# A change to a kernel

A Trainium2 kernel in raw Bass for eight cores. Each change is traced through the code before it is run; then its result is given, and at the end why.

## The inputs

From the reference program:

~~~python
D_MODEL = 1024
BATCH = 1
SEQ = 1024
DEPTH = 2
N_MIXERS = 2
N_FNET = (DEPTH + 1) // 2
N_RWKV = DEPTH // 2
FNET_GROUPS = 4
FNET_GROUP_DIM = D_MODEL // FNET_GROUPS
HEAD_DIM = 64
N_HEADS = D_MODEL // HEAD_DIM
N_DIR = 2
R_DECAY = max(32, int(round(1.8 * D_MODEL ** 0.5 / 32)) * 32)
R_AAA = max(32, int(round(1.8 * D_MODEL ** 0.5 / 32)) * 32)
R_GATE = max(32, int(round(0.6 * D_MODEL ** 0.8 / 32)) * 32)
D_FF = 256 * ((8 * D_MODEL // 3 + 255) // 256)
CONV_WIDTH = 3
RMS_EPS = 1e-6
GN_EPS = 64e-5
L2_EPS = 1e-12
kernel_name = 'hybrid_fnet_rwkv7_encoder'
_drawn_inputs = setup_inputs
def setup_inputs(seed: int = 0) -> dict:
    key = jax.random.key(seed)
    ks = iter(jax.random.split(key, 32))
    nrm = lambda shape, scale: jax.random.normal(next(ks), shape, jnp.float32) * scale
    uni = lambda shape, lo, hi: jax.random.uniform(next(ks), shape, jnp.float32, lo, hi)
    d = D_MODEL
    return {
        'x': nrm((BATCH, SEQ, d), 1.0),
        'norm_mix_g': 1.0 + nrm((DEPTH, d), 0.05),
        'norm_ffn_g': 1.0 + nrm((DEPTH, d), 0.05),
        'norm_final_g': 1.0 + nrm((d,), 0.05),
        'fnet_w_o': nrm((N_FNET, d, d), d ** -0.5),
        'fnet_b_o': nrm((N_FNET, d), 0.01),
        'rwkv_mu': uni((N_RWKV, 2, 6, d), 0.0, 0.5),
        'rwkv_w_rkv': nrm((N_RWKV, 3, d, d), d ** -0.5),
        'rwkv_w0': uni((N_RWKV, N_DIR, d), -6.0, -1.0),
        'rwkv_w1': nrm((N_RWKV, N_DIR, d, R_DECAY), d ** -0.5),
        'rwkv_w2': nrm((N_RWKV, N_DIR, R_DECAY, d), 0.1 * R_DECAY ** -0.5),
        'rwkv_a0': nrm((N_RWKV, N_DIR, d), 0.1),
        'rwkv_a1': nrm((N_RWKV, N_DIR, d, R_AAA), d ** -0.5),
        'rwkv_a2': nrm((N_RWKV, N_DIR, R_AAA, d), R_AAA ** -0.5),
        'rwkv_g1': nrm((N_RWKV, d, R_GATE), d ** -0.5),
        'rwkv_g2': nrm((N_RWKV, R_GATE, d), R_GATE ** -0.5),
        'rwkv_k_k': 0.85 + nrm((N_RWKV, d), 0.05),
        'rwkv_k_a': 1.0 + nrm((N_RWKV, d), 0.05),
        'rwkv_r_k': nrm((N_RWKV, N_HEADS, HEAD_DIM), 0.1),
        'rwkv_ln_w': 1.0 + nrm((N_RWKV, d), 0.05),
        'rwkv_ln_b': nrm((N_RWKV, d), 0.01),
        'rwkv_w_o': nrm((N_RWKV, d, d), d ** -0.5),
        'ffn_w_in': nrm((DEPTH, d, 2 * D_FF), d ** -0.5),
        'ffn_conv_w': nrm((DEPTH, CONV_WIDTH, 2 * D_FF), CONV_WIDTH ** -0.5),
        'ffn_conv_b': nrm((DEPTH, 2 * D_FF), 0.01),
        'ffn_w_out': nrm((DEPTH, D_FF, d), D_FF ** -0.5),
    }
def setup_inputs(seed=0):
    import zlib
    import numpy as np
    out = dict(_drawn_inputs(seed))
    spreads = {}
    factors = {'fnet_b_o': 4.031,
     'rwkv_w1': 8.0,
     'rwkv_w2': 8.0,
     'rwkv_a0': 3.952,
     'rwkv_ln_w': 2.882,
     'rwkv_ln_b': 21.933,
     'ffn_conv_b': 5.827}
    for name, (base, spread) in spreads.items():
        noise = np.random.default_rng([zlib.crc32(name.encode()), seed]).standard_normal(out[name].shape)
        drawn = base * np.exp(spread * noise) if base else spread * noise
        out[name] = jnp.asarray(drawn.astype(out[name].dtype))
    for name, factor in factors.items():
        out[name] = (out[name] * factor).astype(out[name].dtype)
    return out
~~~

## The kernel

This version passes the check below. Parts that the changes do not touch are left out, as marked.

~~~python
from contextlib import ExitStack
import numpy as np
import concourse.bass as bass
from concourse import mybir
F32 = mybir.dt.float32
F32R = mybir.dt.float32r
I32 = mybir.dt.int32
ALU = mybir.AluOpType
ACT = mybir.ActivationFunctionType
AX = mybir.AxisListType
P = 128
D = 1024
S = 1024
KT = D // P
HALF = 512
GROUPS = 4
# ... lines 17 to 22 left out
HD = 64
NZ = 2
CH = 64
NCH = S // CH
# ... lines 27 to 52 left out
    def sb(self, name, shape, dt=F32):
        return self.stack.enter_context(self.nc.sbuf_tensor(f"{self.stage}_{name}", shape, dt))
    def ps(self, name, shape, dt=F32):
# ... lines 56 to 58 left out
def after(eng, sem, count):
    if not (isinstance(count, int) and count <= 0):
        eng.wait_ge(sem, count)
# ... lines 62 to 68 left out
    for dst, src in ahead:
        sp.dma_start(dst, src).then_inc(done, 16)
    sp.wait_ge(done, 16 * len(ahead))
def identity(pool, idn, done, count):
    pool.memset(idn[:, :], 0.0).then_inc(done, 1)
    pool.wait_ge(done, count + 1)
    pool.affine_select(out=idn[:, :], in_=idn[:, :], compare_op=ALU.not_equal, fill=1.0, base=0, pattern=[[-1, P]],
                       channel_multiplier=1).then_inc(done, 1)
# ... lines 77 to 94 left out
def fnet(nc, sems, io, h, x_hi, x_lo, rstd, ahead):
# ... lines 96 to 107 left out
    te, to = ([h[:, 2 * u + i, :].rearrange("p (g d) -> p g d", g=GROUPS) for u in range(2)] for i in range(2))
# ... lines 109 to 116 left out
    with Buffers(nc, "fn", sems) as b:
# ... lines 118 to 140 left out
        ps = b.ps("ps", [P, 8, HALF])
# ... lines 142 to 156 left out
        with nc.Block() as block:
# ... lines 158 to 221 left out
            def _(act):
# ... lines 223 to 260 left out
                def spread(n):
                    u = n % 2
                    act.wait_ge(s["wf"], 2 * n + 2)
                    after(act, s["pe_n"], n - 1)
                    act.copy(w_hi[u], wf[u]).then_inc(s["w_hi"], 1)
# ... lines 266 to 418 left out
            def _(pe):
# ... lines 420 to 478 left out
                small = ps[:, 7, 0:2 * GROUPS].rearrange("p (g n) -> p g n", g=GROUPS)
# ... lines 480 to 483 left out
                small = ps[:, 7, 2 * GROUPS:2 * GROUPS + 2]
# ... lines 485 to 832 left out
def mix_project(nc, sems, old_sems, put_sems, io, scr, fetch, kall, h, rstd, w_hi, w_lo, w, gain, mu, pick, spare):
# ... lines 834 to 840 left out
    with Buffers(nc, "mp", sems) as b:
# ... lines 842 to 854 left out
        ps = b.ps("ps", [P, 8, HALF])
# ... lines 856 to 899 left out
        left, turns, stored = {}, {}, {}
# ... lines 901 to 1136 left out
OWN = CH * 2
BLOCKS = S // OWN
NPOS = NCH - OWN // CH
# ... lines 1140 to 1142 left out
def states(nc, sems, old_sems, put_sems, s_first, io, scr, fetch, keys, first, k_o, hn_o, wide_h, v_o, hid_o, r_o, g_o, early_tile, pc_o,
           edge):
    NB, LEN = CH // 16, NPOS * CH
    NTB = LEN // P
    BP = 2 * NB * NPOS
    HL, HH = slice(0, HD), slice(HD, P)
    half = (HL, HH)
    NPAIR = NPOS // 2
# ... lines 1151 to 1164 left out
    with Buffers(nc, "st", sems) as b:
# ... lines 1166 to 1169 left out
        kk, sq, inv, sg, ag, ep = (once[:, int(bounds[n]):int(bounds[n + 1])] for n in range(6))
# ... lines 1171 to 1195 left out
        LF, DI = ([early_tile[:, n * LEN:(n + 1) * LEN].rearrange("p (n t) -> p n t", t=CH), b.sb(f"{name}1", [P, NPOS, CH])]
# ... lines 1197 to 1202 left out
        M, Y2, Y0 = (mid_[:, n * LEN:(n + 1) * LEN].rearrange("p (n t) -> p n t", t=CH) for n in range(3))
        BT = b.sb("BT", [P, NPOS, HD])
        sub, tri, prod = (b.sb(n, [BP, 16, 16]) for n in ("sub", "tri", "prod"))
# ... lines 1206 to 1223 left out
        pm = b.ps("pm", [P, 2, 8, CH])
# ... lines 1225 to 1280 left out
        MEM_FIRST, MEM_DONE = 7, 33
# ... lines 1282 to 1319 left out
        with nc.Block() as block:
            @block.sync
            def _(sp):
# ... lines 1323 to 1329 left out
                def load_receptance(n):
# ... lines 1331 to 1334 left out
                    for tile_, dst, k, c in pieces(n):
                        src = io["w_rkv"][0, k.start * P:k.stop * P, tile_ * P + c.start:tile_ * P + c.stop]
                        sp.dma_start(dst, src.rearrange("(k p) n -> p k n", p=P)).then_inc(s_w0[tile_], 16)
                def send_blocks(t):
                    q = t % 2
                    sp.wait_ge(s["gd"], taken["L", t, 1][1])
                    for hh in range(2):
                        for k in range(NB):
                            p0 = HD * hh + 16 * k
# ... lines 1344 to 1349 left out
                def return_blocks(t):
# ... lines 1351 to 1356 left out
                    for hh in range(2):
                        for k in range(NB):
                            p0 = HD * hh + 16 * k
# ... lines 1360 to 1390 left out
            def _(pool):
                done = [0]
                def ordered(make):
                    after(pool, s["mem"], done[0])
                    make().then_inc(s["mem"], 1)
                    done[0] += 1
# ... lines 1397 to 1401 left out
                ordered(lambda: pool.affine_select(out=idn[:, :], in_=idn[:, :], compare_op=ALU.not_equal, fill=1.0, base=0,
                                                   pattern=[[-1, P]], channel_multiplier=1))
# ... lines 1404 to 1411 left out
                ordered(lambda: pool.affine_select(out=tri[:, :, :], in_=tri[:, :, :], compare_op=ALU.not_equal, fill=1.0,
                                                   base=0, pattern=[[-1, 16], [1, 16]], channel_multiplier=0))
                for hh in range(2):
                    eye = one[half[hh], hh, :]
                    ordered(lambda eye=eye: pool.affine_select(out=eye, in_=eye, compare_op=ALU.not_equal, fill=1.0, base=0,
                                                               pattern=[[-1, HD]], channel_multiplier=1))
                    up, lw = upper[half[hh], :], lower[half[hh], :]
                    of = off[half[hh], :].rearrange("p (a b) -> p a b", b=16)
                    ordered(lambda up=up: pool.affine_select(out=up, in_=up, compare_op=ALU.is_ge, fill=0.0, base=-1,
                                                             pattern=[[1, CH]], channel_multiplier=-1))
                    ordered(lambda lw=lw: pool.affine_select(out=lw, in_=lw, compare_op=ALU.is_ge, fill=0.0, base=-1,
                                                             pattern=[[-1, CH]], channel_multiplier=1))
                    ordered(lambda of=of: pool.affine_select(out=of, in_=of, compare_op=ALU.is_ge, fill=0.0, base=-1,
                                                             pattern=[[16, NB], [0, 16]], channel_multiplier=-1))
# ... lines 1426 to 1430 left out
                ordered(lambda: pool.affine_select(out=flip[:, :], in_=flip[:, :], compare_op=ALU.not_equal, fill=1.0, base=1 - P,
                                                   pattern=[[1, P]], channel_multiplier=1))
# ... lines 1433 to 1446 left out
                def values(t):
# ... lines 1448 to 1452 left out
                    src = scr["vrow"][0:LEN, t * P:(t + 1) * P].rearrange("(n s) (h i) -> s n h i", s=CH, h=2)
# ... lines 1454 to 1490 left out
            def _(act):
# ... lines 1492 to 1564 left out
                def own_keys():
                    act.wait_ge(s_own_key, 16 * EDGE)
                    tail = kg[:, EDGE - 1, :].rearrange("p (k t) -> p k t", t=CH)
                    for dst, k0, k1 in ((k_o, 0, KT), (hid_o, KT, KT + 2)):
                        for c, src in edges(kg, 1, k0, k1):
                            act.copy(dst[:, :, c], src).then_inc(s["own"], 1)
                        act.copy(dst[:, :, WIN - 1:WIN], tail[:, k0:k1, CH - 1:CH]).then_inc(s["own"], 1)
                def body(i, early, mid, late, linked):
                    t = i + 2
                    def steps(*places):
                        for n in places if linked else ():
                            carry(i - 1, n)
                            if i == KT and n == 12:
                                act.wait_ge(s["gate"], 1)
                                for dst, src in taken_out(g_o, g_bank):
                                    act.copy(dst, src).then_inc(s["end"], 1)
                    if i == -1:
                        act.wait_ge(s["mem"], MEM_DONE)
# ... lines 1583 to 1609 left out
                    if early:
                        act.wait_ge(s["dve"], V_N * t + V_NORM)
                        after(act, s["dve"], V_N * (t - 1) + V_K)
                        act.copy(inv[:, :].rearrange("p (k h d) -> p k h d", h=2, d=HD),
                                 norm[:, :, :].unsqueeze(3).to_broadcast([P, NTB, 2, HD])).then_inc(s["act"], 1)
# ... lines 1615 to 1658 left out
            def _(dve):
# ... lines 1660 to 1671 left out
                dve.wait_ge(s["mem"], MEM_FIRST)
# ... lines 1673 to 1677 left out
                def take(kind, t, g):
                    at = place[kind, t, g]
                    dve.wait_ge(s["gram"], at + 1)
                    src = pg[:, at % 2, 0:NPAIR, :]
                    if kind == "L":
                        after(dve, s["merge"], M_N * (t - 2) + m_place["M", 1] + 1)
                        dve.tensor_tensor(pairs(LF[t % 2][:, :, :])[:, :, g, :], src,
                                          upper[:, :].unsqueeze(1).to_broadcast([P, NPAIR, CH]), ALU.mult).then_inc(s["gd"], 1)
                    else:
                        after(dve, s["merge"], M_N * t)
                        dve.tensor_tensor(slots(AR)[:, :, 1 + g, :], src,
                                          lower[:, :].unsqueeze(1).to_broadcast([P, NPAIR, CH]), ALU.mult).then_inc(s["gd"], 1)
                def substitute(t, rows):
                    if 1 in rows:
                        dve.wait_ge(s["rd"], 16 * t + 16)
                        after(dve, s["iw"], 16 * t)
                    for r in rows:
                        after(dve, s["sub"], 30 * t + 2 * (r - 1))
                        dve.tensor_tensor(prod[:, 0:r, 0:r], tri[:, 0:r, 0:r].rearrange("p s j -> p j s"),
                                          sub[:, 0:r, r:r + 1].rearrange("p s o -> p o s").to_broadcast([BP, r, r]),
                                          ALU.mult).then_inc(s["sub"], 1)
                        dve.wait_ge(s["sub"], 30 * t + 2 * r - 1)
                        dve.tensor_reduce(tri[:, r, 0:r], prod[:, 0:r, 0:r], AX.X, ALU.add).then_inc(s["sub"], 1)
                    if 15 in rows:
                        dve.wait_ge(s["sub"], 30 * t + 30)
                        dve.sem_inc(s["inv"], 1)
                def add(kind, dst, i, g):
                    at = m_place[kind, g]
                    dve.wait_ge(s["merge"], M_N * i + at + 1)
                    dve.tensor_tensor(dst[:, UNITS[g], :], pm[:, at % 2, 0:size(UNITS[g]), :], Y0[:, UNITS[g], :],
                                      ALU.add).then_inc(s["md"], 1)
                def operator(i, n):
                    g, odd = n // 2, n % 2
                    at = m_place["O", n]
                    dve.wait_ge(s["merge"], M_N * i + at + 1)
                    after(dve, s["link"], NPOS * (i - 1))
                    shape = [P, size(PAIRED[g]), 2, HD]
                    dve.tensor_tensor(ops[i % 2][:, odd::2, :, :][:, PAIRED[g]], pairs(pm[:, at % 2, 0:size(UNITS[g]), :]),
                                      one[:, :, :].unsqueeze(1).to_broadcast(shape), ALU.add).then_inc(s["md"], 1)
# ... lines 1717 to 1755 left out
                def own_inputs():
# ... lines 1757 to 1761 left out
                    for c, src in edges(hg, 2, 0, KT):
                        dve.tensor_copy(wide_h[:, :, c], src).then_inc(s["wide"], 1)
# ... lines 1764 to 1799 left out
                def own_bk(z, some=range(4)):
# ... lines 1801 to 1803 left out
                    dve.wait_ge(s["merge"], M_N * (KT - 1))
                    for n in some:
                        f, src, hh = 2 + n // 2, (ag_o[z], sg_o[z])[n // 2], n % 2
# ... lines 1807 to 1822 left out
                def own_edges():
# ... lines 1824 to 1829 left out
                    dve.wait_ge(s["we"], NZ)
# ... lines 1831 to 1849 left out
                def body(i, early, mid, late, linked):
# ... lines 1851 to 1854 left out
                    if i == -1:
                        dve.wait_ge(s["mem"], MEM_DONE)
# ... lines 1857 to 1904 left out
            def _(pe):
                pe.wait_ge(s["mem"], MEM_FIRST)
# ... lines 1907 to 1918 left out
                def within(kind, t, g):
# ... lines 1920 to 1933 left out
                    mm.then_inc(s["gram"], 1)
                def merge(t, *kinds):
                    lf, di, x = LF[t % 2], DI[t % 2], abk[t % 2]
                    factors = {"M": (lf, di), "Y0": (di, BT), "Y1": (M, Y0), "Y2": (M, Y1), "Y3": (M, Y2)}
                    needs = {"M": (), "Y0": (), "Y1": ("M", "Y0"), "Y2": ("Y1",), "Y3": ("Y2",), "O": ("Y3",)}
                    for at, (kind, g) in enumerate(merges):
                        if kind not in kinds:
                            continue
                        gg = g // 2 if kind == "O" else g
                        sem, value = m_taken[merges[at - 2]]
                        after(pe, s[sem], per_tile[sem] * (t if at >= 2 else t - 1) + value if at >= 2 or t else 0)
                        for need in needs[kind]:
                            sem, value = m_taken[need, gg]
                            pe.wait_ge(s[sem], per_tile[sem] * t + value)
                        if kind == "M":
                            pe.wait_ge(s["f"], t + 1)
                            pe.wait_ge(s["ir"], 128 * t + 128)
                        if kind == "Y0":
                            pe.wait_ge(s["ga"], taken["B", t, 1][1])
                        if kind == "O":
                            pe.wait_ge(s["gd"], taken["R", t, 1][1])
                        for n in range(size(UNITS[gg])):
                            j = UNITS[gg].start + n
                            if kind == "O":
                                h = half[g % 2]
                                for a in range(2):
                                    pe.matmul(pm[half[a], at % 2, n, :], AR[h, j, a, :], Y3[h, j, :], start=n == 0, stop=False)
                                continue
                            for h in half:
                                mm = pe.matmul(pm[h, at % 2, n, :], factors[kind][0][h, j, :], factors[kind][1][h, j, :],
                                               start=True, stop=True)
                        for j in range(UNITS[gg].start, UNITS[gg].stop) if kind == "O" else ():
                            hh, c = j % 2, j - j % 2 + g % 2
                            mm = pe.matmul(pm[half[1 - hh], at % 2, j - UNITS[gg].start, :], x[:, 2, c, :], one[:, hh, :], start=False,
                                           stop=j + 2 >= UNITS[gg].stop)
                        mm.then_inc(s["merge"], 1)
# ... lines 1970 to 1986 left out
                def own_hidden():
                    pe.wait_ge(s["v"], 3)
                    pe.wait_ge(s["mem"], MEM_DONE)
# ... lines 1990 to 2011 left out
                def own_norm():
                    pe.wait_ge(s["mem"], MEM_DONE)
# ... lines 2014 to 2054 left out
                def body(i, early, mid, late, linked):
                    t = i + 2
                    left = iter(range(NPOS))
# ... lines 2058 to 2151 left out
def own_output(nc, sems, io, y_o, before, last, edge, bonus, g_o, h_o, h2, n2, ahead):
    (ask, step_in, br, kv) = edge
    HL, HH = slice(0, HD), slice(HD, P)
    with Buffers(nc, "oo", sems) as b:
# ... lines 2156 to 2166 left out
        pm = b.ps("pm", [P, KT, 256])
# ... lines 2168 to 2185 left out
        with nc.Block() as block:
# ... lines 2187 to 2230 left out
            def _(act):
# ... lines 2232 to 2235 left out
                act.activation(sd[:, :, :], pm[:, :, 0:WIN], ACT.Sqrt, bias=eps[:, 0:1]).then_inc(s_a, 1)
# ... lines 2237 to 2275 left out
def own_feed_forward(nc, sems, io, out, out_stored, h2, n2, w, wo, c, gain):
    RW = FF_RING
    in_view = io["ffn_in"][1].rearrange("(k p) n -> p k n", p=P)
    with Buffers(nc, "of", sems) as b:
# ... lines 2280 to 2304 left out
        with nc.Block() as block:
# ... lines 2306 to 2319 left out
            def _(pool):
# ... lines 2321 to 2323 left out
                pool.affine_select(out=idn[:, :], in_=idn[:, :], compare_op=ALU.not_equal, fill=1.0, base=0,
                                   pattern=[[-1, P]], channel_multiplier=1).then_inc(s_mem, 1)
# ... lines 2326 to 2357 left out
            def _(act):
                def spread(i):
                    after(act, s_wo[i % RW], 16 * (i // RW))
                    after(act, s_dn, i - 1)
                    act.copy(wo_hi[i % 2][:, :, :], wo[i % RW][:, :, :]).then_inc(s_whi, 1)
# ... lines 2363 to 2419 left out
                    f = slice(hf * HALF, (hf + 1) * HALF)
                    dve.scalar_tensor_tensor(y[:, f], dn[:, hf, :], stat[:, 2:3], gain[:, f], ALU.mult, ALU.mult).then_inc(s_n, 1)
                dve.wait_ge(s_n, 3)
                dve.sem_inc(s_n, 1)
def recurrence(nc, sems, old_sems, s_first, scr, pc, first, St, spare, G, BK, ask, y_o, before):
    NP = NZ * KT
    NCH = OWN // CH
    NB = CH // 16
    G, BK = ([t[:, n] for n in range(OWN // CH)] for t in (G, BK))
    with Buffers(nc, "wkv", sems) as b:
        SV = [b.sb(f"SV{i}", [P, NP, 2, HD]) for i in range(2)]
# ... lines 2431 to 2445 stand in the diff
        off = b.sb("off", [P, CH])
        pg = b.ps("pg", [P, 2, 4, P])
        pm = b.ps("pm", [P, 2, 8, CH])
        pq = b.ps("pq", [P, 2, 8, CH])
# ... lines 2450 to 2464 stand in the diff
                def load(n, q):
                    after(sp, s["pe_x"], 2 * n - 2)
                    after(sp, s["pe_y"], 2 * n - 2)
                    after(sp, s["pe_s"], 2 * n - 2)
                    after(sp, s["tr"], 4 * n - 4)
                    for hh in range(2):
# ... lines 2471 to 2504 stand in the diff
                def ordered(make):
                    after(pool, s["mem"], done[0])
                    make().then_inc(s["mem"], 1)
                    done[0] += 1
                ordered(lambda: pool.memset(mask[:, :, :], 1.0))
                for hh in range(2):
                    for f in range(2):
                        mk = mask[HD * hh:HD * hh + HD, f, :]
                        ordered(lambda mk=mk, f=f: pool.affine_select(
                            out=mk, in_=mk, compare_op=ALU.is_ge, fill=0.0, base=f - 1, pattern=[[1, CH]],
                            channel_multiplier=-1))
# ... lines 2516 to 2532 stand in the diff
                        ordered(lambda hh=hh, q=q: pool.memset(LR[q][other[hh], :, 1 + hh, :], 0.0))
                pool.wait_ge(s["mem"], MEM_DONE)
                for n in range(NCH):
                    q = n % 2
                    pool.wait_ge(s[f"vt{q}"], 64 * (n // 2) + 64)
                    for hh in range(2):
                        after(pool, s["vc"], 2 * n + hh)
                        pool.tensor_copy(UV[q][other[hh], :, hh, :], SV[q][other[hh], :, hh, :]).then_inc(s["vc"], 1)
                pool.wait_ge(s["vc"], 2 * NCH)
                for n in range(NCH):
                    pool.wait_ge(s["tri"], 16 * n + 16)
                    after(pool, s["f"], n)
                    after(pool, s["pe_m"], 2 * n)
                    pool.tensor_tensor(F[:, :, :], LR[n % 2][:, :, 0, :], off[:, :].unsqueeze(1).to_broadcast([P, NP, CH]),
# ... lines 2547 to 2549 left out
            def _(pe):
                def gram(n, q):
                    for u in range(4):
                        bank = pairs_of_banks[u % 2]
                        after(pe, s["tri"], 16 * n + 4 * u - 4)
                        for k in range(4):
                            for hh in range(2):
                                mm = pe.matmul(bank[hh][:, k * P:(k + 1) * P], BK[q][half[hh], 4 * u + k, :, :],
                                               G[q][half[hh], 4 * u + k, hh, :, :], start=True, stop=True)
                                if k == 3:
                                    mm.then_inc(s["gram"], 1)
                def turn(n, q):
                    for u, bank in enumerate((py, pm)):
                        after(pe, s["bt"], 4 * n + 2 * u - 2)
                        for k in range(8):
                            for hh in range(2):
                                mm = pe.transpose(bank[:, hh, k, :],
                                                  BK[q][half[hh], 8 * u + k, :, :].rearrange("p f t -> p (f t)"),
                                                  idn[half[hh], half[hh]])
                                if k == 7:
                                    mm.then_inc(s["tr"], 1)
                def small(out, lhs, rhs):
                    for k in range(8):
                        for hh in range(2):
# ... lines 2574 to 2584 stand in the diff
                    after(pe, s["sv"], 4 * n)
                    pe.wait_ge(s["in"], 3)
                    for g in range(2):
                        after(pe, s["sum"], 2 * n + g - 1)
                        for k in range(8):
                            for hh in range(2):
                                j = 8 * g + k
# ... lines 2592 to 2606 stand in the diff
                            for hh in range(2):
                                j = 8 * g + k
                                mm = pe.matmul(pq[half[hh], g, k, :], BT[q][:, j, hh, :], UV[q][:, j, hh, :],
                                               start=True, stop=True)
                        mm.then_inc(s["pe_s"], 1)
                    for g in range(2):
                        after(pe, s["y"], 2 * n + g - 1)
                        pe.wait_ge(s["bt"], 4 * NCH)
                        for k in range(8):
                            j = 8 * g + k
                            for hh in range(2):
                                pe.matmul(py[half[hh], g, k, :], SV[q][:, j, hh, :], G[q][:, j, hh, 1, :], start=True,
                                          stop=False)
                            for hh in range(2):
                                mm = pe.matmul(py[half[hh], g, k, :], UV[q][:, j, hh, :], LR[q][:, j, 1 + hh, :],
                                               start=False, stop=True)
                        mm.then_inc(s["pe_y"], 1)
                for n in range(NCH):
                    gram(n, n % 2)
                    pe.wait_ge(s["mem"], MEM_IDN)
                    turn(n, n % 2)
                pe.wait_ge(s["tri"], 16 * NCH)
                pe.wait_ge(s_first, 16 * NZ)
                for j in range(NP):
                    for h in half:
                        mm = pe.matmul(pg[h, 0, 0, j:j + 1], first[h, j, :], ask[h, j // KT, j % KT:j % KT + 1], start=True,
# ... lines 2633 to 2640 stand in the diff
                def turned(n, q):
                    for g in range(4):
                        hh, j0 = g % 2, 8 * (g // 2)
                        act.wait_ge(s["tr"], 4 * n + g + 1)
                        after(act, s["pe_s"], 2 * n - 2)
                        act.copy(BT[q][:, j0:j0 + 8, hh, :], (py, pm)[g // 2][:, hh, :, :]).then_inc(s["bt"], 1)
                def merged(n):
# ... lines 2648 to 2655 stand in the diff
                        act.wait_ge(s["pe_x"], 2 * n + g + 1)
                        act.copy(X[:, gs, :], pq[:, g, :, :]).then_inc(s["x"], 1)
# ... lines 2658 to 2665 stand in the diff
                        after(act, s["pe_y"], 2 * n)
                        for hh in range(2):
                            act.copy(SV[1 - q][half[hh], gs, hh, :], St[half[hh], gs, :]).then_inc(s["sv"], 1)
                    for g in range(2):
                        gs = slice(8 * g, 8 * g + 8)
                        act.wait_ge(s["pe_y"], 2 * n + g + 1)
                        act.copy(y_o[:, n, gs, :], py[:, g, :, :]).then_inc(s["y"], 1)
                act.wait_ge(s_first, 16 * NZ)
                for hh in range(2):
# ... lines 2675 to 2684 stand in the diff
                def triangles(n, q, some):
                    for g in some:
                        hh, j0 = g % 2, 4 * (g // 2)
                        dve.wait_ge(s["gram"], 8 * n + g + 1)
                        bank = pairs_of_banks[g // 2 % 2][hh]
                        for part, dst in ((other[hh], G[q][other[hh], j0:j0 + 4, hh, :, :]),
                                          (half[hh], LR[q][half[hh], j0:j0 + 4, 0:2 + hh:1 + hh, :])):
                            mk = mask[part, :, :].unsqueeze(1).to_broadcast([HD, 4, 2, CH])
                            dve.tensor_tensor(dst, bank[part, :].rearrange("p (j f t) -> p j f t", f=2, t=CH), mk,
# ... lines 2694 to 2716 stand in the diff
                        after(dve, s["st"], 2 * n + g - 1)
                        dve.tensor_tensor(sum_[:, gs, :], pq[:, g, :, :], St[:, gs, :], ALU.add).then_inc(s["sum"], 1)
                        dve.wait_ge(s["sum"], 2 * n + g + 1)
                        after(dve, s["sv"], 4 * n)
                        decay = pc[:, bass.ds(n, 1), gs].rearrange("p c j -> p (c j)").unsqueeze(2).to_broadcast([P, 8, HD])
                        dve.tensor_tensor(St[:, gs, :], sum_[:, gs, :], decay, ALU.mult).then_inc(s["st"], 1)
                dve.wait_ge(s["mem"], MEM_MASK)
# ... lines 2724 to 2738 stand in the diff
    "fnet_gain": (P, D), "fnet_fold": (D, D), "fnet_nyq": (P, D), "fnet_b": (P, KT),
    "mix_gain": (P, KT), "ffn_gain": (2, P, KT), "final_gain": (P, D),
    "mu": (6, P, KT, 2), "w_rkv": (3, D, D), "w1": (D, NZ * RANK), "w2": (NZ * RANK, D),
    "a1": (D, NZ * RANK), "a2": (NZ * RANK, D), "g1": (D, RG), "g2": (RG, D), "vec": (P, 7, KT), "bias": (P, D),
    "ln": (P, 2, KT), "w_o": (D, D), "ffn_in": (2, D, 2 * DFF), "ffn_out": (2, DFF, D), "ffn_conv": (2, P, 2 * FT, 4),
    "turned": (P, S), "dirs": (P, NPOS * CH), "rows": (P, NPOS * CH), "go_on": (P, NPOS), "pick": (P, BLOCKS),
    "place": (P, 2 * S // P), "gather": (P, G_VALUE + 1), "inside": (P, WIN),
}
WHOLE = ("turned", "place", "gather")
def program(nc, io, out):
    scr = {n: nc.dram_tensor(f"scr_{n}", list(shape), F32, kind="Internal").ap() for n, shape in {
# ... lines 2750 to 2757 stand in the diff
    with ExitStack() as shared:
        out_stored = shared.enter_context(nc.semaphore("out_stored"))
        everywhere = shared.enter_context(nc.sbuf_tensor("everywhere", [P, KT * S + S], F32))
        fetch = shared.enter_context(nc.sbuf_tensor("fetch", [P, G_VALUE + 1], I32))
        h = everywhere[:, 0:KT * S].rearrange("p (k t) -> p k t", k=KT)
        rstd = everywhere[:, KT * S:]
        kall = everywhere[:, 0:NPOS * LINE].rearrange("p (n k t) -> p n k t", k=KT + 2, t=CH)
        first_sems, mix_sems, put_sems, states_sems, later_sems = (Semaphores(nc) for _ in range(5))
        def act_pair(b, name, shape):
            return b.sb(name + "_hi", shape, F32R), b.sb(name + "_lo", shape, F32R)
        with Buffers(nc, "l0", first_sems) as top:
# ... lines 2769 to 2780 left out
            feed_forward(nc, first_sems, "f0", h, rstd, ff_gain, x_hi, x_lo, ff_w, io["ffn_in"][0], io["ffn_out"][0], taps,
                         scr["h"].rearrange("(c p) (k t) -> c p k t", p=P, t=CH), ahead, io["w_rkv"][1],
                         [mix_w[:, 0, :], mix_w[:, 1, :]] + [t[:, :, :].rearrange("p k n -> p (k n)") for t in ff_w])
            mix_project(nc, mix_sems, first_sems, put_sems, io, scr, fetch, kall, h, rstd, x_hi, x_lo, mix_w, mix_gain, mu, pick, ff_w)
        first_sems.free()
        with Buffers(nc, "l1", later_sems) as top:
            first = top.sb("first", [P, NZ * KT, HD])
            k_o = top.sb("k_o", [P, KT, WIN])
            widths = [KT * (WIN + 2), KT * WIN, KT * (WIN + 2), KT * WIN, KT * WIN, 2 * WIN]
            spare = top.sb("own", [P, sum(widths)])
# ... lines 2791 to 2795 left out
            pc = top.sb("pc", [P, OWN // CH, NZ * KT])
            edge = [top.sb(n, [P, NZ, KT] + more) for n, more in (("ask", []), ("step", [2]), ("br", []), ("kv", []))]
            early_tile = top.sb("early", [P, 5 * NPOS * CH])
            s_first = put_sems.make("st_s_first")
            states(nc, states_sems, mix_sems, put_sems, s_first, io, scr, fetch, everywhere, first, k_o, hn_o, wide_h, v_o, hid_o, r_o, g_o,
# ... lines 2801 to 2807 left out
            recurrence(nc, later_sems, states_sems, s_first, scr, pc, first, last, spare[:, widths[0] + widths[1]:], G, BK, edge[0], y_o, before)
# ... lines 2809 to 2859 left out
    for z, on in enumerate((ahead, ~ahead)):
# ... lines 2861 to 2888 left out
def layout(x, norm_mix_g, norm_ffn_g, norm_final_g, fnet_w_o, fnet_b_o, rwkv_mu, rwkv_w_rkv, rwkv_w0, rwkv_w1,
# ... lines 2890 to 2894 left out
    half, last = by_group[:, 0:P], np.zeros((P, D), np.float32)
# ... lines 2896 to 2921 left out
def kernel(**inputs):
# ... lines 2923 to 2933 left out
    for name, shape in INPUTS.items():
        assert maps[0][name].shape == shape, (name, maps[0][name].shape, shape)
        io[name] = nc.dram_tensor(name, list(shape), I32 if name in WHOLE else F32, kind="ExternalInput").ap()
# ... lines 2937 to 2940 left out
~~~

## The check

Each version is built for the chip and then run in the instruction-level simulator with its race detector on. The run must end, and the outputs must be finite and agree with the reference within bounds. A version can fail by a data race, a semaphore race, a deadlock, NaN or inf, wrong values, a read of memory that it has not written, or a refusal by the build. The simulator fills memory that was never written with NaN and refuses most reads of bytes that still belong to an earlier tile.

## Change 1, to the kernel above

~~~diff
--- before.py
+++ after.py
@@ -2431,15 +2431,15 @@
         UV = [b.sb(f"UV{i}", [P, NP, 2, HD]) for i in range(2)]
         LR = [b.sb(f"LR{i}", [P, NP, 3, CH]) for i in range(2)]
         BT = [b.sb(f"BT{i}", [P, NP, 2, HD]) for i in range(2)]
-        sub = b.sb("sub", [P, 16, 16])
-        inv = b.sb("inv", [P, 16, 16])
+        sub = [b.sb(f"sub{i}", [P, 16, 16]) for i in range(2)]
+        inv = b.sb("inv", [P, 2, 16, 16])
         prod = b.sb("prod", [P, 16, 16])
-        DI = b.sb("DI", [P, NP, CH])
+        DI, DIt = ([b.sb(f"{n}{i}", [P, NP, CH]) for i in range(2)] for n in ("DI", "DIt"))
         F = b.sb("F", [P, NP, CH])
-        M = b.sb("M", [P, NP, CH])
-        DIt = b.sb("DIt", [P, NP, CH])
-        invt = b.sb("invt", [P, 16, 16])
-        U1, U2, U3 = (b.sb(f"U{i}", [P, NP, HD]) for i in range(3))
+        M = (b.sb("M", [P, NP, CH]), DI[0])
+        invt = sub
+        U1, U2 = (b.sb(f"U{i}", [P, NP, HD]) for i in range(2))
+        U3 = U1
         X, sum_ = (spare[:, i * NP * HD:(i + 1) * NP * HD].rearrange("p (j t) -> p j t", t=HD) for i in range(2))
         idn = b.sb("idn", [P, P])
         mask = b.sb("mask", [P, 2, CH])
@@ -2450,15 +2450,21 @@
         py = b.ps("py", [P, 2, 8, CH])
         pairs_of_banks = ([pg[:, n, :, :].rearrange("p k c -> p (k c)") for n in range(2)],
                           [pq[:, n, :, :].rearrange("p k c -> p (k c)") for n in range(2)])
-        names = ("mem", "in", "vt0", "vt1", "gram", "tri", "tr", "bt", "wr", "rd", "sub", "inv", "iw", "ir", "f", "pe_m", "m",
-                 "pe_x", "x", "pe_u1", "u1", "pe_u2", "u2", "pe_u3", "u3", "pe_u", "u", "vc", "pe_s", "sum", "st", "sv", "pe_y",
+        names = ("mem", "in", "vt0", "vt1", "gram", "tri", "tr", "bt", "wr0", "wr1", "rd", "sub", "inv", "iw", "ir", "irt", "f", "pe_m", "m",
+                 "uv", "pe_x", "x", "pe_u1", "u1", "pe_u2", "u2", "pe_u3", "u3", "pe_u", "u", "vc", "pe_s", "sum", "st", "sv", "pe_y",
                  "y", "ask", "before")
         s = {n: b.sem(f"s_{n}") for n in names}
-        MEM_MASK, MEM_IDN, MEM_DONE = 5, 7, 18
+        MEM_MASK, MEM_IDN, MEM_INV, MEM_DONE = 5, 7, 10, 21
         HL = slice(0, HD)
         HH = slice(HD, P)
         half = (HL, HH)
         other = (HH, HL)
+        def send_half(eng, n, hh):
+            eng.wait_ge(s["tri"], 16 * n + 16)
+            for k in range(NB):
+                p0 = HD * hh + 16 * k
+                eng.dma_start(scr["blocks"][n, hh, k].rearrange("j s t -> s j t"),
+                              LR[n][p0:p0 + 16, :, 0, 16 * k:16 * k + 16]).then_inc(s[f"wr{n}"], 16)
         with nc.Block() as block:
             @block.sync
             def _(sp):
@@ -2471,34 +2477,34 @@
                         for z, rows in enumerate((scr["vrow"][NPOS * CH:S, :], scr["own_vt"])):
                             vsrc = rows[n * CH:(n + 1) * CH, :].rearrange("s (t h i) -> s t h i", t=KT, h=2)
                             sp.dma_start(SV[q][other[hh], z * KT:(z + 1) * KT, hh, :], vsrc[:, :, hh, :]).then_inc(s[f"vt{q}"], 16)
-                def exchange(n, q):
+                def take_in(n):
+                    sp.wait_ge(s[f"wr{n}"], 128)
+                    sp.dma_start(sub[n][:, :, :].rearrange("p s t -> p (s t)"),
+                                 scr["blocks"][n].rearrange("h k j s t -> (h k j) (s t)")).then_inc(s["rd"], 16)
+                def put_back(n):
+                    sp.wait_ge(s["inv"], n + 1)
+                    for name, t in (("inverse", inv[:, n, :, :]), ("inverse_t", invt[n][:, :, :])):
+                        sp.dma_start(scr[name][n].rearrange("h k j s t -> (h k j) (s t)"),
+                                     t.rearrange("p s t -> p (s t)")).then_inc(s["iw"], 16)
+                def spread(n, dst, name, landed):
+                    sp.wait_ge(s["iw"], 32 * n + 32)
                     for hh in range(2):
-                        sp.wait_ge(s["tri"], 16 * n + 16)
                         for k in range(NB):
                             p0 = HD * hh + 16 * k
-                            sp.dma_start(scr["blocks"][hh, k].rearrange("j s t -> s j t"),
-                                         LR[q][p0:p0 + 16, :, 0, 16 * k:16 * k + 16]).then_inc(s["wr"], 16)
-                    sp.wait_ge(s["wr"], 128 * n + 128)
-                    after(sp, s["inv"], n)
-                    sp.dma_start(sub[:, :, :].rearrange("p s t -> p (s t)"),
-                                 scr["blocks"].rearrange("h k j s t -> (h k j) (s t)")).then_inc(s["rd"], 16)
-                    sp.wait_ge(s["inv"], n + 1)
-                    sp.dma_start(scr["inverse"].rearrange("h k j s t -> (h k j) (s t)"),
-                                 inv[:, :, :].rearrange("p s t -> p (s t)")).then_inc(s["iw"], 16)
-                    sp.dma_start(scr["inverse_t"].rearrange("h k j s t -> (h k j) (s t)"),
-                                 invt[:, :, :].rearrange("p s t -> p (s t)")).then_inc(s["iw"], 16)
-                    sp.wait_ge(s["iw"], 32 * n + 32)
-                    after(sp, s["pe_u"], 2 * n)
-                    for dst, src in ((DI, "inverse"), (DIt, "inverse_t")):
-                        for hh in range(2):
-                            for k in range(NB):
-                                p0 = HD * hh + 16 * k
-                                sp.dma_start(dst[p0:p0 + 16, :, 16 * k:16 * k + 16],
-                                             scr[src][hh, k].rearrange("j s t -> s j t")).then_inc(s["ir"], 16)
+                            sp.dma_start(dst[n][p0:p0 + 16, :, 16 * k:16 * k + 16],
+                                         scr[name][n, hh, k].rearrange("j s t -> s j t")).then_inc(s[landed], 16)
                 for n in range(NCH):
                     load(n, n % 2)
                 for n in range(NCH):
-                    exchange(n, n % 2)
+                    send_half(sp, n, 0)
+                    take_in(n)
+                sp.wait_ge(s["mem"], MEM_DONE)
+                put_back(0)
+                spread(0, DI, "inverse", "ir")
+                put_back(1)
+                spread(0, DIt, "inverse_t", "irt")
+                spread(1, DI, "inverse", "ir")
+                spread(1, DIt, "inverse_t", "irt")
             @block.gpsimd
             def _(pool):
                 done = [0]
@@ -2516,17 +2522,18 @@
                 ordered(lambda: pool.memset(idn[:, :], 0.0))
                 ordered(lambda: pool.affine_select(out=idn[:, :], in_=idn[:, :], compare_op=ALU.not_equal, fill=1.0,
                                                    base=0, pattern=[[-1, P]], channel_multiplier=1))
-                ordered(lambda: pool.memset(inv[:, :, :], 0.0))
-                ordered(lambda: pool.affine_select(out=inv[:, :, :], in_=inv[:, :, :], compare_op=ALU.not_equal,
-                                                   fill=1.0, base=0, pattern=[[-1, 16], [1, 16]],
-                                                   channel_multiplier=0))
+                ordered(lambda: pool.memset(inv[:, :, :, :], 0.0))
+                for n in range(2):
+                    ordered(lambda n=n: pool.affine_select(out=inv[:, n, :, :], in_=inv[:, n, :, :], compare_op=ALU.not_equal,
+                                                           fill=1.0, base=0, pattern=[[-1, 16], [1, 16]],
+                                                           channel_multiplier=0))
                 ordered(lambda: pool.memset(off[:, :], 1.0))
                 for hh in range(2):
                     mk = off[HD * hh:HD * hh + HD, :].rearrange("p (a b) -> p a b", b=16)
                     ordered(lambda mk=mk: pool.affine_select(
                         out=mk, in_=mk, compare_op=ALU.is_ge, fill=0.0, base=-1, pattern=[[16, NB], [0, 16]],
                         channel_multiplier=-1))
-                for t in (DI, DIt):
+                for t in (*DI, *DIt):
                     ordered(lambda t=t: pool.memset(t[:, :, :], 0.0))
                 for hh in range(2):
                     for q in range(2):
@@ -2574,11 +2581,12 @@
                             mm = pe.matmul(out(half[hh], k), lhs(half[hh], k), rhs(half[hh], k), start=True, stop=True)
                     return mm
                 def merge(n):
-                    pe.wait_ge(s["ir"], 256 * n + 256)
+                    pe.wait_ge(s["ir"], 128 * n + 128)
                     pe.wait_ge(s["f"], n + 1)
                     pe.wait_ge(s["bt"], 4 * NCH)
+                    after(pe, s["u3"], 2 * n)
                     for g in range(2):
-                        small(lambda h, k: pm[h, g, k, :], lambda h, k: DI[h, 8 * g + k, :],
+                        small(lambda h, k: pm[h, g, k, :], lambda h, k: DI[n][h, 8 * g + k, :],
                               lambda h, k: F[h, 8 * g + k, :]).then_inc(s["pe_m"], 1)
                 def advance(n, q, landed):
                     pe.wait_ge(s[f"vt{q}"], landed)
@@ -2592,15 +2600,20 @@
                                 mm = pe.matmul(pq[half[hh], g, k, :], G[q][:, j, hh, 0, :], SV[q][:, j, hh, :],
                                                start=True, stop=True)
                         mm.then_inc(s["pe_x"], 1)
-                    for out, ps, left, right, need in (("pe_u1", pm, M, X, "x"), ("pe_u2", pq, M, U1, "u1"),
-                                                       ("pe_u3", pm, M, U2, "u2"), ("pe_u", pq, DIt, U3, "u3")):
+                    for out, ps, left, right, need in (("pe_u1", pm, M[n], X, "x"), ("pe_u2", pq, M[n], U1, "u1"),
+                                                       ("pe_u3", pm, M[n], U2, "u2"), ("pe_u", pq, DIt[n], U3, "u3")):
+                        if out == "pe_u":
+                            pe.wait_ge(s["irt"], 128 * n + 128)
                         for g in range(2):
                             pe.wait_ge(s["m"], 2 * n + 2)
                             pe.wait_ge(s[need], 2 * n + g + 1)
                             small(lambda h, k: ps[h, g, k, :], lambda h, k: left[h, 8 * g + k, :],
                                   lambda h, k: right[h, 8 * g + k, :]).then_inc(s[out], 1)
+                    if n + 1 < NCH:
+                        merge(n + 1)
                     for g in range(2):
-                        pe.wait_ge(s["u"], 4 * n + 2 * g + 2)
+                        pe.wait_ge(s["u"], 2 * n + g + 1)
+                        pe.wait_ge(s["uv"], 2 * n + g + 1)
                         pe.wait_ge(s["vc"], 2 * n + 2)
                         pe.wait_ge(s["bt"], 4 * NCH)
                         for k in range(8):
@@ -2633,8 +2646,8 @@
                                        stop=True)
                 mm.then_inc(s["ask"], 1)
                 pe.wait_ge(s["mem"], MEM_DONE)
+                merge(0)
                 for n in range(NCH):
-                    merge(n)
                     advance(n, n % 2, 64 * (n // 2 + 1))
             @block.scalar
             def _(act):
@@ -2648,8 +2661,7 @@
                     for g in range(2):
                         gs = slice(8 * g, 8 * g + 8)
                         act.wait_ge(s["pe_m"], 2 * n + g + 1)
-                        after(act, s["pe_u"], 2 * n)
-                        act.copy(M[:, gs, :], pm[:, g, :, :]).then_inc(s["m"], 1)
+                        act.copy(M[n][:, gs, :], pm[:, g, :, :]).then_inc(s["m"], 1)
                 def advanced(n, q):
                     for g in range(2):
                         gs = slice(8 * g, 8 * g + 8)
@@ -2658,8 +2670,9 @@
                     for g in range(2):
                         gs = slice(8 * g, 8 * g + 8)
                         act.wait_ge(s["pe_u"], 2 * n + g + 1)
-                        for hh in range(2):
-                            act.copy(UV[q][half[hh], gs, hh, :], pq[half[hh], g, :, :]).then_inc(s["u"], 1)
+                        act.copy(UV[q][HL, gs, 0, :], pq[HL, g, :, :]).then_inc(s["u"], 1)
+                    if n + 1 < NCH:
+                        merged(n + 1)
                     for g in range(2):
                         gs = slice(8 * g, 8 * g + 8)
                         act.wait_ge(s["st"], 2 * n + g + 1)
@@ -2675,10 +2688,11 @@
                     act.copy(SV[0][half[hh], :, hh, :], first[half[hh], :, :]).then_inc(s["in"], 1)
                 for n in range(NCH):
                     turned(n, n % 2)
+                    send_half(act, n, 1)
                 act.wait_ge(s["ask"], 1)
                 act.copy(before[:, :, :].rearrange("p z k -> p (z k)"), pg[:, 0, 0, 0:NP]).then_inc(s["before"], 1)
+                merged(0)
                 for n in range(NCH):
-                    merged(n)
                     advanced(n, n % 2)
             @block.vector
             def _(dve):
@@ -2694,23 +2708,26 @@
                                               ALU.mult).then_inc(s["tri"], 1)
                 def substitute(n):
                     dve.wait_ge(s["rd"], 16 * n + 16)
-                    after(dve, s["iw"], 32 * n)
                     for t in range(1, 16):
                         after(dve, s["sub"], 30 * n + 2 * (t - 1))
-                        dve.tensor_tensor(prod[:, 0:t, 0:t], inv[:, 0:t, 0:t].rearrange("p s j -> p j s"),
-                                          sub[:, 0:t, t:t + 1].rearrange("p s o -> p o s").to_broadcast([P, t, t]),
+                        dve.tensor_tensor(prod[:, 0:t, 0:t], inv[:, n, 0:t, 0:t].rearrange("p s j -> p j s"),
+                                          sub[n][:, 0:t, t:t + 1].rearrange("p s o -> p o s").to_broadcast([P, t, t]),
                                           ALU.mult).then_inc(s["sub"], 1)
                         dve.wait_ge(s["sub"], 30 * n + 2 * t - 1)
-                        dve.tensor_reduce(inv[:, t, 0:t], prod[:, 0:t, 0:t], AX.X, ALU.add).then_inc(s["sub"], 1)
+                        dve.tensor_reduce(inv[:, n, t, 0:t], prod[:, 0:t, 0:t], AX.X, ALU.add).then_inc(s["sub"], 1)
                     dve.wait_ge(s["sub"], 30 * n + 30)
-                    dve.tensor_copy(invt[:, :, :], inv[:, :, :].rearrange("p t j -> p j t")).then_inc(s["inv"], 1)
+                    dve.tensor_copy(invt[n][:, :, :], inv[:, n, :, :].rearrange("p t j -> p j t")).then_inc(s["inv"], 1)
                 def solved(n):
                     for ready, ps, done, dst in (("pe_u1", pm, "u1", U1), ("pe_u2", pq, "u2", U2), ("pe_u3", pm, "u3", U3)):
                         for g in range(2):
                             gs = slice(8 * g, 8 * g + 8)
                             dve.wait_ge(s[ready], 2 * n + g + 1)
                             dve.tensor_tensor(dst[:, gs, :], ps[:, g, :, :], X[:, gs, :], ALU.add).then_inc(s[done], 1)
-                def advanced(n):
+                def advanced(n, q):
+                    for g in range(2):
+                        gs = slice(8 * g, 8 * g + 8)
+                        dve.wait_ge(s["pe_u"], 2 * n + g + 1)
+                        dve.tensor_copy(UV[q][HH, gs, 1, :], pq[HH, g, :, :]).then_inc(s["uv"], 1)
                     for g in range(2):
                         gs = slice(8 * g, 8 * g + 8)
                         dve.wait_ge(s["pe_s"], 2 * n + g + 1)
@@ -2724,15 +2741,14 @@
                 triangles(0, 0, range(8))
                 dve.wait_ge(s_first, 16 * NZ)
                 dve.tensor_copy(St[:, :, :], first[:, :, :]).then_inc(s["in"], 1)
-                triangles(1, 1, range(4))
-                dve.wait_ge(s["mem"], MEM_DONE)
+                triangles(1, 1, range(8))
+                dve.wait_ge(s["mem"], MEM_INV)
                 substitute(0)
-                triangles(1, 1, range(4, 8))
                 substitute(1)
                 dve.wait_ge(s["in"], 3)
                 for n in range(NCH):
                     solved(n)
-                    advanced(n)
+                    advanced(n, n % 2)
 INPUTS = {
     "x_tok": (S, D), "x_mirror": (FOLD, D), "x_feat": (D, S), "alt": (1, FOLD + 2),
     "cos_tok": (FOLD, FOLD + 2), "sin_tok": (FOLD, FOLD), "grp": (P, 6 * P), "nyq": (HD, 5 * P),
@@ -2750,8 +2766,8 @@
         "h": (NCH * P, KT * CH), "own_rstd": (P, WIN + 2), "key": (NCH * P, LINE), "vt": (2 * S, HALF),
         "snaps": ((SNAPS + 1) * P, KT * CH), "parts": (2, CH // 16, NPOS, 16, 16), "solved": (2, CH // 16, NPOS, 16, 16),
         "own_vt": (OWN, D),
-        "blocks": (2, CH // 16, NZ * KT, 16, 16), "inverse": (2, CH // 16, NZ * KT, 16, 16),
-        "inverse_t": (2, CH // 16, NZ * KT, 16, 16)}.items()}
+        "blocks": (2, 2, CH // 16, NZ * KT, 16, 16), "inverse": (2, 2, CH // 16, NZ * KT, 16, 16),
+        "inverse_t": (2, 2, CH // 16, NZ * KT, 16, 16)}.items()}
     scr["vrow"] = scr["vt"].rearrange("(s b) n -> s (b n)", b=2)
     scr["keys"] = scr["key"].rearrange("(c p) (k t) -> c p k t", p=P, t=CH)
     scr["snap"] = scr["snaps"].rearrange("(b p) (k t) -> b p k t", p=P, t=CH)
~~~

### Trace

1. Hunks in order.
 - Tiles: `sub` becomes two tiles, `inv` becomes [P,2,16,16], and `DI` and `DIt` become pairs. `M = (new, DI[0])`, `invt = sub`, `U3 = U1`.
 - Semaphores: `wr` is split into `wr0`/`wr1`, and `irt` and `uv` are new. `MEM_INV=10`, `MEM_DONE=21`. The helper `send_half` is added.
 - SP: `exchange` is split into `take_in`, `put_back` and `spread`.
 - Pool: one more `inv` select and two more memsets.
 - PE: `merge` reads `DI[n]`, waits on `ir`/`u3`, and merge(1) moves inside advance(0). `pe_u` waits on `irt`, and `pe_s` waits on `u` and `uv`.
 - ACT: `merged(1)` moves inside advanced(0). ACT copies only the low half of U and sends half 1.
 - DVE: copies the high half of U, and `substitute` loses its `iw` wait and runs after all of triangles(1).
 - DRAM: `blocks`, `inverse` and `inverse_t` gain a leading 2.

2. Constants. `OWN=128` and `CH=64`, so NCH=2, NP=16, NB=4. Pool increments: mask 1+4=5, idn 7, inv memset 8, two selects 10, `off` 1+2 gives 13, four DI/DIt memsets 17, four LR memsets 21. Both constants agree. `ordered` chains each operation after the previous one, so mem≥10 does mean `inv` is ready.

3. Space. Per partition: sub +1 KiB, inv +1 KiB, two more DI/DIt tiles +8 KiB, invt −1 KiB, U3 −4 KiB, which nets +5 KiB. The total cannot be formed because the persistent tiles are partly left out. Three semaphores are added, and nothing printed shows a limit being met.

4. Is `M[1]` = `DI[0]` overwritten too early? `merged(1)` waits `pe_m`≥3, and merge(1) follows merge(0) on PE. The Trainium skill's TensorE page states that matmuls complete in program order, so merge(0)'s reads of `DI[0]` are over. In advance(1), `pe_u` reads `DIt[1]`, a different tile. The alias closes, given that the DMA writes to `DI[0]` had landed before merge(0). That premise is tested in step 9.

5. `invt = sub`: `dve.wait_ge(s["sub"], 30 * n + 30)` stands before the copy, so every read of `sub[n]` is over. `U3 = U1`: `pe_u2` reads U1, and DVE writes U3 after `pe_u3` ≥ 2n+1. All `pe_u2` matmuls come earlier on PE, so this closes.

6. PSUM.
 - merge(1) writes `pm` after u3≥2, so DVE's reads of U3(0) are over. `pe_u1`(1) waits m≥4, so ACT's reads of merge(1) are over.
 - ACT reads `pq[HL, g]` while DVE reads `pq[HH, g]`: one bank, quadrants 0-1 against 2-3. The Trainium skill's PSUM page says different quadrants of one bank run clean.
 - `pe_s` overwrites bank g after u≥2n+g+1 and uv≥2n+g+1. For n=1, g=1 both counts are 4, and each engine makes one increment per g. This closes.

7. Deadlock? ACT: turned(0) needs tr 4, and send_half(0) needs tri 16, from DVE's triangles(0). PE gram(1) then needs only tri values DVE reaches without ACT. ACT's merged(1) needs merge(1), which needs ir 256, f≥2 and u3≥2. Pool's second F needs pe_m≥2, which merge(0) gives, and SP needs only inv and iw. PE's merge(1) stands before its u/uv waits, and ACT does its U copies before merged(1). No cycle appears.

8. Send side. `send_half(sp, n, 0)` and `send_half(act, n, 1)` give `wr{n}` 4+4 DMAs of 16, which is 128. The wait is for the whole total of that n's own semaphore, so no other increment can stand in. `blocks[n]` is separate for each n. The `iw` count: put_back(0) gives 32, spread(0, DI) waits for 32 before put_back(1) is issued, and spread(1) waits 64, the full total. These close.

9. `rd`, `ir` and `irt` take increments from both n. Is each first wait unambiguous?
 - SP issues take_in(0) (+16 on `rd`) and never waits on `rd`. It goes on to send_half(sp,1,0), waits `wr1`≥128, and issues take_in(1) (+16 on the same `rd`).
 - DVE runs all of triangles(1), so tri reaches 32 and take_in(1) can be released. Only afterwards comes `dve.wait_ge(s["rd"], 16 * n + 16)` with 16 for n=0. Both transfers may then be in flight.
 - The `wr1` wait covers the sends. The Trainium skill's DMA page says each DMA posts its increments per engine, that completion is not FIFO per issuing engine, and that two in-flight DMAs on one semaphore can meet the first one's wait with the second's increments. So rd≥16 may be a mix, with part of `sub[0]` not landed.

10. Does something later order it? The removed exchange(1) could start only behind exchange(0)'s `inv`≥1 wait, and `inv` 1 follows DVE's rd≥16. Now `sp.wait_ge(s["inv"], n + 1)` is inside put_back, after both take_ins. Nothing orders DVE's first wait before the second increment.

11. `ir`: spread(0, DI) issues 8 DMAs for 128. put_back(1) waits inv≥2, spread(0, DIt) follows, and spread(1, DI) waits iw≥64 and issues 8 more on the same `ir`. None of these waits is on `ir` itself, and the old `after(sp, s["pe_u"], 2 * n)` is gone. PE's merge(0) waits ir≥128 and may be satisfied by increments from both groups. `irt` has the same shape: spread(0, DIt) and spread(1, DIt), with PE waiting irt≥128 for n=0. The second waits, for 256, are totals and are safe. By contrast, the value loads, also on SP, use separate `vt0` and `vt1`.

12. Remaining reads. `inv[:, n]` is initialised for both n, and all DI/DIt tiles are zeroed before `sp.wait_ge(s["mem"], MEM_DONE)` lets the spreads start. DVE's copy from PSUM to SBUF and DMAs from the ACT queue are both legal. UV's high half, slot 1, has the DVE copy as its writer, under `uv`.

13. Weighing. Aliases, banks, counts and progress hold. The fault met first is `rd`: the wait for 16 can be met by take_in(0) together with take_in(1). The same holds for ir≥128 and irt≥128. Its data consequence would be early reads of `sub[0]`, `DI[0]` or `DIt[0]`, but the root is a wait that different increments can meet. In ordinary timing the earlier DMA has probably landed long before, so values may well be right and only a race check would object. The forecast is a semaphore race, with some chance of passing if the check takes same-queue DMAs as ordered.

Verdict before the run: it fails with a semaphore race (chance of passing: 30 in 100).

### Result

The version failed with a semaphore race.

~~~text
SemaphoreRace: PE (I-15273) waits for semaphore $115 wkv_s_irt >= 128, which can be met by SP (I-14741) (incremented it to 16), SP (I-14742) (incremented it to 32), SP (I-14743) (incremented it to 48), SP (I-14744) (incremented it to 64), SP (I-14745) (incremented it to 80), SP (I-14746) (incremented it to 96), SP (I-14747) (incremented it to 112), SP (I-14748) (incremented it to 128) and also by SP (I-14759) (incremented it to 144), SP (I-14760) (incremented it to 160), SP (I-14761) (incremented it to 176), SP (I-14762) (incremented it to 192), SP (I-14763) (incremented it to 208), SP (I-14764) (incremented it to 224), SP (I-14765) (incremented it to 240), SP (I-14766) (incremented it to 256): on hardware the wait may pass after either.
~~~

## Trying a fix

Step 11 found it: PE's wait for `wkv_s_irt` at 128 can be met by the first spread's increments, 16 to 128, or the second's, 144 to 256. SP must see each earlier total before issuing more; the same guard covers `ir`, and one in `take_in` covers `rd`.

~~~diff
--- before.py
+++ after.py
@@ -2479,4 +2479,5 @@
                             sp.dma_start(SV[q][other[hh], z * KT:(z + 1) * KT, hh, :], vsrc[:, :, hh, :]).then_inc(s[f"vt{q}"], 16)
                 def take_in(n):
+                    after(sp, s["rd"], 16 * n)
                     sp.wait_ge(s[f"wr{n}"], 128)
                     sp.dma_start(sub[n][:, :, :].rearrange("p s t -> p (s t)"),
@@ -2488,4 +2489,5 @@
                                      t.rearrange("p s t -> p (s t)")).then_inc(s["iw"], 16)
                 def spread(n, dst, name, landed):
+                    after(sp, s[landed], 128 * n)
                     sp.wait_ge(s["iw"], 32 * n + 32)
                     for hh in range(2):
~~~

SP now issues the second group on `rd`, `ir` or `irt` only after that semaphore's first total, 16 or 128, so later increments are ordered after the counted ones. The waits depend only on DMAs that SP issued earlier, so no cycle arises, and no count, semaphore or tile changes. The remaining risk is a fault that the first report hid, in the aliases of `DI[0]` and `sub`. Chance of passing: 86 in 100.

The patched version passed the check.

The run confirms that the guards clear the reported race and that the check meets no other fault; it was not made on a chip. They cure the fault, and no issue of a second group now overlaps the landing of the first on `rd`, `ir` or `irt`. The guards for `rd` and `ir` were not tested alone, and no message shows those two racing, so neither is proven needed. No other printed place calls for the same mend.

## Why change 1 failed

A wait for at least a count is sound when each increment it does not count is ordered after the wait or after the counted increments. The message states the ambiguity, and the Trainium skill's DMA page gives the chip's reason: two DMAs in flight on one semaphore can fill each other's count. Before the change, `after(sp, s["pe_u"], 2 * n)` held back the second return group. A chip could be harmed: PE may read `DIt[0]` while a block still holds Pool's zeros.

The trace in hindsight. The forecast was right. Step 11 decided it and named the pair reported on `irt`. Step 13's "The fault met first is `rd`" is not borne out by the report, which is on `irt`. No message shows `rd` or `ir`; other DMAs and full waits stand between their two rounds: SP's wait for `wr1` at 128 on sends issued behind take_in(0), and its wait for `iw` at 64 on put_back(1), issued behind spread(0, DI). What steps 9, 11 and 13 claim of the first waits on `rd` and `ir` is therefore not borne out: the run that reported `irt` had no guards and had passed the waits on `rd` before it. Step 8's closing of `iw` holds: put_back(1) follows SP's own wait for 32, and 64 is the full total. The recounts of 21 for `MEM_DONE`, 128 per `wr`, and +5 KiB agree with the code. For the two groups on `irt`, which have the eight DMAs of `spread(1, DI, "inverse", "ir")` between them, the result settles the doubt of step 13: being on one queue did not order them. Step 3 could not form the space total; the patched version, with the same tiles, shows that it fits.

To carry over. When a change splits a serial DMA exchange into stages so that two rounds can be in flight, check for every shared completion semaphore that round two's increments are ordered after the wait for round one's count or after the increments which that wait counts; otherwise that wait is not sound.
